# A change to a kernel

A Trainium2 kernel in raw Bass. Each change is traced through the code before it is run; then its result is given, and at the end why.

## The inputs

From the reference program:

~~~python
D_MODEL = 2048
BATCH = 1
SEQ = 512
DEPTH = 1
DEC_BATCH = 8
DEC_SEQ = 8
PAST_LEN = 2048
PAGE_SIZE = 128
ATT_WIDTH = D_MODEL // 2
SSM_WIDTH = D_MODEL - ATT_WIDTH
HEAD_DIM = 128
N_ATT_HEADS = ATT_WIDTH // HEAD_DIM
SSM_GROUP = 16
N_SSM_GROUPS = SSM_WIDTH // SSM_GROUP
SSM_STATE = 64
D_FF = 4 * D_MODEL
Q_BLOCK = 128
ALPHA = (2 * DEPTH) ** 0.25
BETA = (8 * DEPTH) ** -0.25
LN_EPS = 1e-5
N_MOD = 6
IN_COLS = 3 * ATT_WIDTH + N_ATT_HEADS + SSM_WIDTH
SCALE = HEAD_DIM ** -0.5
FORGET_BIAS_LO = 2.0
FORGET_BIAS_HI = 10.0
kernel_name = "fox_s5_parallel_heads_deepnorm_adaln_step"
~~~

The reference program's inputs, by name, type and shape:

~~~text
x_prompt: float32 [1, 512, 2048]
x_sample: float32 [8, 8, 2048]
c_prompt: float32 [1, 2048]
c_sample: float32 [8, 2048]
cache_k: float32 [1, 160, 128, 8, 128]
cache_v: float32 [1, 160, 128, 8, 128]
cache_logf: float32 [1, 160, 128, 8]
state_ssm_re: float32 [1, 8, 64, 64]
state_ssm_im: float32 [1, 8, 64, 64]
page_table: int32 [8, 16]
w_ada: float32 [1, 2048, 12288]
b_ada: float32 [1, 12288]
w_in: float32 [1, 2048, 4104]
b_f: float32 [1, 8]
w_o: float32 [1, 2048, 2048]
a_re: float32 [1, 64, 64]
a_im: float32 [1, 64, 64]
log_dt: float32 [1, 64]
b_re: float32 [1, 64, 64, 16]
b_im: float32 [1, 64, 64, 16]
c_re: float32 [1, 64, 16, 64]
c_im: float32 [1, 64, 16, 64]
d_skip: float32 [1, 64, 16]
w_glu: float32 [1, 64, 16, 32]
b_glu: float32 [1, 64, 32]
ln1_g: float32 [1, 2048]
ln1_b: float32 [1, 2048]
w_up: float32 [1, 2048, 8192]
w_down: float32 [1, 8192, 2048]
ln2_g: float32 [1, 2048]
ln2_b: float32 [1, 2048]
~~~

## The kernel

This version passes the check below. Parts that the changes do not touch are left out, as marked.

~~~python
import math
from contextlib import ExitStack
import concourse.bass as bass
from concourse import mybir
ALU = mybir.AluOpType
ACT = mybir.ActivationFunctionType
AX = mybir.AxisListType
F32 = mybir.dt.float32
F32R = mybir.dt.float32r
I32 = mybir.dt.int32
P = 128
D = 2048
KC = D // P
SEQ = 512
NB = 8
# ... lines 16 to 21 left out
AW = H * DH
# ... lines 23 to 25 left out
G = 64
GC = 16
NST = 64
T = 8
NCH = SEQ // T
NJ = NCH + NB
GP = G // 2
# ... lines 33 to 48 left out
CW = 512
# ... lines 50 to 61 left out
def program(nc, a, o):
    with ExitStack() as ctx:
        base = 16512
        end = 229368
        def at(name, shape, off, dt=F32):
            n = 4
            for s in shape[1:]:
                n *= s
            assert base + off + n <= end, (name, base + off + n, end)
            return nc.alloc_sbuf_tensor_at(name, shape, dt, offset=base + off)
# ... lines 72 to 78 stand in the diff
                  "d_const": ("hsel", 1), "totl": ("lf_e", 1), "offs": ("f_acc", 1), "D": ("lg", 1),
                  "D_out": ("v_out", 64), "exp": ("p_T", 32), "pt_t": ("p_t", 32), "pt_ev": ("kout", 8),
                  "o_n": ("kturn", 8), "o_T": ("tokT", 3), "o_ev": ("lfT", 1), "z2": ("lfo", 1),
                  "mix_hi": ("X_re", 16), "mix_lo": ("X_im", 16), "mix_lo_v": ("silu", 1), "x1": ("X_t", 16), "r_hi": ("X_T", 16),
                  "r_lo": ("s_acc", 16), "r_sq": ("S_ev", 16), "y_row": ("y_acc", 16), "y_out": ("gelu", 16),
                  "y_acc2": ("glu", 16)}
# ... lines 85 to 88 left out
        def S(name):
            if name in REUSED:
                name = REUSED[name][0]
            if name not in sems:
                sems[name] = ctx.enter_context(nc.semaphore(name))
            return sems[name]
# ... lines 95 to 102 left out
        W0 = 20224
        ident = const("ident", [P, P])
# ... lines 105 to 121 left out
        m8 = const("m8", [P, T])
        assert pos[0] <= W0, pos[0]
        SL = GK * CW * 4
        raw = [at(f"raw{i}", [P, GK, CW], W0 + i * SL) for i in range(NR)]
        whi = [at(f"whi{i}", [P, GK, CW], W0 + (NR + i) * SL, F32R) for i in range(NW)]
        wlo = [at(f"wlo{i}", [P, GK, CW], W0 + (NR + NW + i) * SL, F32R) for i in range(NW)]
        adr = [at(f"adr{i}", [P, GK, CW], W0 + (NR + 2 * NW + i) * SL) for i in range(3)]
        X0 = W0 + (NR + 2 * NW + 3) * SL
# ... lines 130 to 132 left out
        R0 = X0 + 73728
        ps = [ctx.enter_context(nc.psum_tensor(f"ps{i}", [P, 512], F32)) for i in range(8)]
# ... lines 135 to 141 left out
        u_d = scratch("u_d", (AW, T, NJ))
# ... lines 143 to 153 left out
        ust = at("ust", [P, 4, T, NCH], R0 + 53248)
# ... lines 155 to 186 left out
        def pe_chunk(e, c, g0, gl0, kinds, nk, hi, lo, sm, free, after=None, need=None):
# ... lines 188 to 218 left out
        def norm_dve(e, own, name, src, t, wait, rnd=0, dst=None, st=None):
# ... lines 220 to 242 left out
        def turn_pe(e, name, src, t, rnd=0):
            e.wait_ge(S(name + "_xn"), TILES * rnd + t + 1)
            for i, (tt, q) in enumerate(GROUPS):
# ... lines 246 to 250 left out
                if t < NT:
                    for b in range(4):
                        mm = nc.tensor.transpose(acc[:, b * P:b * P + P],
                                                 src[:, (4 * q + b) * P:(4 * q + b + 1) * P], ident[:, :])
                else:
                    for b in range(8):
                        mm = nc.tensor.transpose(acc[:, b * NS:b * NS + NS],
                                                 src[0:NS, (8 * q + b) * P:(8 * q + b + 1) * P], ident[0:NS, 0:NS])
# ... lines 259 to 270 left out
        def modulate(e, own, j):
# ... lines 272 to 281 left out
            sc = modT[:, KC + 4 * j:KC + 4 * j + 4, 1:1 + NB].unsqueeze(3).to_broadcast(shape)
            sh = modT[:, ks, 1:1 + NB].unsqueeze(3).to_broadcast(shape)
            own(nc.vector.tensor_tensor(v, v, sc, ALU.mult))
            nc.vector.tensor_tensor(v, v, sh, ALU.add).then_inc(S("m_val"), 1)
# ... lines 286 to 303 left out
        def turn_dve(e, own, name, t, shift):
            for i, (tt, q) in enumerate(GROUPS):
# ... lines 306 to 318 left out
                else:
# ... lines 320 to 323 left out
                    sh = modT[:, shift * KC + 8 * q:shift * KC + 8 * q + 8, 1:1 + NB]
                    own(nc.vector.tensor_tensor(vv, ps[i % 2][:, :].rearrange("p (k b q) -> p k b q", k=8, b=NB),
                                                sc.unsqueeze(3).to_broadcast(shape), ALU.mult))
                    nc.vector.tensor_tensor(vv, vv, sh.unsqueeze(3).to_broadcast(shape),
# ... lines 328 to 375 left out
        def gate_prompt(half, cs):
            return gate_d[half, 0:1, cs].to_broadcast([P, cs.stop - cs.start])
        def gate_sample(half, cs):
            return gate_d[half, 1:1 + NB, cs].unsqueeze(1).to_broadcast([NB, NQ, cs.stop - cs.start])
        def ada_evac(e, own, ev):
            kind, m = ev
            i = gate_index(m)
            if kind == "turn":
# ... lines 384 to 387 left out
                nc.vector.tensor_tensor(m4, m4, badaT[:, 4 * m:4 * m + 4].unsqueeze(2).to_broadcast([P, 4, 9]),
# ... lines 389 to 394 left out
        def ada_event_pe(e, ev):
            kind, m = ev
            i = gate_index(m)
            if kind == "turn":
# ... lines 399 to 403 left out
                for b in range(4):
                    mm = nc.tensor.transpose(ps[7][:, b * P:b * P + P], gpart[m % 2][:, b * P:b * P + P], ident[:, :])
# ... lines 406 to 408 left out
            for b in range(4):
                mm = nc.tensor.transpose(ps[7][0:1 + NB, b * P:b * P + P], modT[:, 4 * m + b, :], ident[:, :])
# ... lines 411 to 440 left out
        def p_sp(e):
# ... lines 442 to 445 left out
            for i, src in enumerate([qs_d, o["k_sample"][0].rearrange("b q h d -> (b q) (h d)"), us_d]):
                e.dma_start(tok[:, i, :], src).then_inc(S("tok_in"), 16)
            e.dma_start(vs[:, :], o["v_sample"][0].rearrange("b q h d -> (b q) (h d)")).then_inc(S("tok_in"), 16)
            e.wait_ge(S("ust_out"), 128)
            for i, n in enumerate(["a_re", "a_im"]):
# ... lines 451 to 466 stand in the diff
                e.dma_start(u_d[k * P:k * P + P, :, NCH:NJ], usb[:, k, :, :]).then_inc(S("usb_out"), 16)
            e.wait_ge(S("lfo"), 1)
            e.dma_start(o["logf_prompt"][0, 0].rearrange("(t p) h -> p t h", p=P), lfo[:, 0:NT, :]).then_inc(
                S("lf_out"), 16)
            e.dma_start(o["logf_sample"][0].rearrange("b q h -> (b q) h"), lfo[0:NS, NT, :]).then_inc(S("lf_out"), 16)
# ... lines 472 to 479 left out
        def p_pe(e):
            e.wait_ge(S("tok_in"), 64)
            ada_ready(e)
            for t in range(NT):
                e.wait_ge(S(f"out{t}"), len(PJ))
            e.wait_ge(S("csum"), len(PJ))
            for i in range(3):
                for b in range(8):
# ... lines 488 to 502 stand in the diff
                nc.tensor.transpose(ps[5][:, t * H:t * H + H], logf[:, t * P:t * P + P], ident[0:H, 0:H])
            nc.tensor.transpose(ps[5][0:NS, NT * H:NT * H + H], logf[:, SEQ:], ident[0:H, 0:H]).then_inc(S("lfT"), 1)
            for n in range(2 * NT):
                t, hh = n // 2, n % 2
                if n >= 2:
                    e.wait_ge(S("kout"), n - 1)
                for b in range(4):
                    mm = nc.tensor.transpose(ps[6 + n % 2][:, b * P:b * P + P],
                                             kT[:, 4 * hh + b, t * P:t * P + P], ident[:, :])
# ... lines 512 to 526 left out
            def turn(h):
                for i in range(NT):
# ... lines 529 to 532 left out
                    for k in range(i + 1):
                        mm = nc.tensor.transpose(ps[4 + i % 2][:, k * P:k * P + P], pb[h % 2][:, i, k * P:k * P + P],
                                                 ident[:, :])
# ... lines 536 to 594 left out
        def p_act(e):
# ... lines 596 to 602 left out
            def exps(h):
                if h >= 2:
                    e.wait_ge(S("p_t"), 4 * (h - 1))
                for i in range(NT):
# ... lines 607 to 609 left out
                    nc.scalar.activation(pb[h % 2][:, i, 0:w], ps[i][:, 0:w], ACT.Exp, bias=pmx[:, n:n + 1],
# ... lines 611 to 625 left out
        kpad_d = scratch("kpad_d", (G, GC, 15 * GC))
        zs_d = scratch("zs_d", (AW, T, NJ))
        GH = GP // 2
        Y = [at(f"Y{i}", [P, GP, T + 1, GC], W0 + 18432 * i) for i in range(2)]
        Sj = at("Sj", [P, NJ, 2, GP], W0 + 36864)
        ytmp = [at(f"ytmp{i}", [P, GH, T + 1, GC], W0 + 36864 + 9216 * i) for i in range(2)]
        expi = at("expi", [P, GP], W0 + 36864 + 8192, I32)
        Z = at("Z", [P, G, NJ], W0 + 36864)
        Hz = at("Hz", [P, GP, 2, 2, NJ], W0 + 55296)
        craw = at("craw", [P, 2, 4, P], W0 + 55296)
        Kst = at("Kst", [32, GP, T * GC], W0 + 59392)
        Kbd = at("Kbd", [P, 2, GP, 32], W0 + 75776)
        zt = at("zt", [P, 8, 112], W0 + 83968)
        U = at("U", [P, G, NJ], W0 + 92160)
        Xn = [at(f"Xn{i}", [P, 2, 2, T, GC], W0 + 110592 + 2048 * i) for i in range(2)]
# ... lines 641 to 648 stand in the diff
        cc = at("cc", [P, 2, GP, GC], R0 + 41472)
        Mb = [at(f"Mb{i}", [P, 8, P], R0 + 33280 + 4096 * i) for i in range(3)]
        P9 = at("P9", [P, T + 1, 2, GP], R0 + 49664)
        PR = at("PR", [P, 2, GP, T], R0 + 45568)
        hs = at("hs", [P, 2, NB, GP], R0 + 47616)
        prm = at("prm", [P, 16, GP], R0 + 51968)
# ... lines 655 to 663 stand in the diff
        eye16 = at("eye16", [32, GC], R0 + 60288)
# ... lines 665 to 676 stand in the diff
            e.wait_ge(S("k_out0"), 32)
            e.wait_ge(S("k_out1"), 32)
            e.wait_ge(S("lf_out"), 32)
            e.wait_ge(S("usb_out"), 128)
            e.wait_ge(S("ust_out"), 128)
            e.wait_ge(S("v_out"), 64)
        def s_sp(e):
            p_done(e)
            for i, n in enumerate(["state_ssm_re", "state_ssm_im"]):
                for k in range(2):
                    e.dma_start(h0r[:, i, k, :], a[n][0, 4 * k:4 * k + 4].rearrange(
                        "b (gp r) n -> (b gp) (r n)", r=2)).then_inc(S("prm_in"), 16)
            for i, n in enumerate(["b_re", "b_im"]):
                e.dma_start(bt[:, i, :, :], a[n][0].rearrange("(gp r) n c -> (r n) gp c", r=2)).then_inc(
                    S("bt_in"), 16)
# ... lines 692 to 697 left out
            for s in range(T):
                e.dma_start(U[s * GC:s * GC + GC, :, :], u_d.rearrange("(g c) s j -> s c g j", c=GC)[s]).then_inc(
                    S("U_in"), 16)
            e.wait_ge(S("zt"), 1)
            e.dma_start(kpad_d.rearrange("g c w -> (g c) w").rearrange("(p x) w -> p x w", p=P)[:, :, 0:112],
                        zt[:, :, :]).then_inc(S("k_out"), 16)
            e.wait_ge(S("K_ev"), 8)
            e.dma_start(kpad_d.rearrange("(gp r) c w -> (r c) gp w", r=2)[:, :, 112:240], Kst[:, :, :]).then_inc(
                S("k_out"), 16)
# ... lines 707 to 725 stand in the diff
                    e.dma_start(o[n + "_sample"][0, 4 * k:4 * k + 4].rearrange("b (gp r) n -> (b gp) (r n)", r=2),
# ... lines 727 to 745 stand in the diff
            mm.then_inc(S("prm_T"), 1)
            e.wait_ge(S("c_raw"), 256)
            for i in range(2):
                for k in range(4):
                    mm = nc.tensor.transpose(ps[2 + i][:, k * P:k * P + P], craw[:, i, k, :], ident[:, :])
# ... lines 751 to 763 left out
            e.wait_ge(S("U_in"), 128)
            e.wait_ge(S("s_prm"), 1)
            def turn(b):
                e.wait_ge(S("X_re"), b + 1)
                e.wait_ge(S("X_im"), b + 1)
                if b >= 2:
                    e.wait_ge(S("X_T"), b - 1)
                for q in range(2):
                    for i in range(2):
                        mm = nc.tensor.transpose(ps[6 + b % 2][:, (2 * q + i) * P:(2 * q + i + 1) * P],
                                                 Xn[b % 2][:, i, q, :, :].rearrange("p s c -> p (s c)"), ident[:, :])
                mm.then_inc(S("X_t"), 1)
            def inputs(b):
                e.wait_ge(S("X_T"), b + 1)
                if b >= 2:
                    e.wait_ge(S("S_ev"), b - 1)
                for q in range(2):
                    for i in range(2):
                        for r in range(2):
                            g = 2 * (2 * b + q) + r
                            mm = nc.tensor.matmul(ps[b % 2][r * 64:r * 64 + 64, (2 * q + i) * NJ:(2 * q + i + 1) * NJ],
                                                  XT[b % 2][:, 2 * q + i, r * 64:r * 64 + 64], U[:, g, :],
                                                  start=True, stop=True)
                mm.then_inc(S("s_acc"), 1)
            turn(0)
            for b in range(NX):
                if b + 1 < NX:
# ... lines 791 to 797 stand in the diff
                for q in range(4):
                    g = 4 * b + q
                    gp, r = g // 2, g % 2
                    acc = ps[2 + b % 4][:, q * NJ:q * NJ + NJ]
                    nc.tensor.matmul(acc, Mb[b // 2 % 3][:, g % 8, :], U[:, g, :], start=True, stop=False)
                    for i in range(2):
# ... lines 804 to 829 stand in the diff
            e.dma_start(pageid[:, :], a["page_table"].rearrange("b (k o) -> (b k) o", o=1)).then_inc(S("pageid"), 16)
            e.dma_start(pages[:, :], a["page_table"].rearrange("(o b) k -> o (b k)", o=1)).then_inc(S("pages_in"), 16)
            nc.gpsimd.memset(zt[:, :, :], 0.0).then_inc(S("zt"), 1)
            nc.gpsimd.memset(Kbd[:, :, :, :], 0.0).then_inc(S("Kbd0"), 1)
            e.wait_ge(S("s_prm"), 1)
            e.wait_ge(S("cc"), 1)
            for k in range(2):
                gs = slice(GH * k, GH * k + GH)
                sh = [P, GH, T + 1, GC]
                pr, pi = (P9[:, :, i, gs].rearrange("p t g -> p g t").unsqueeze(3).to_broadcast(sh) for i in (0, 1))
                cr, ci = (cc[:, i, gs, :].unsqueeze(2).to_broadcast(sh) for i in (0, 1))
# ... lines 841 to 844 left out
                e.wait_ge(S("Y_im"), k + 1)
            for b in range(NX):
                if b >= 2:
                    e.wait_ge(S("X_t"), b - 1)
                x_part(e, own, nc.gpsimd, xtmp2, b, 1).then_inc(S("X_im"), 1)
# ... lines 850 to 863 stand in the diff
            pr, pi = (PR[:, k, gs, :].unsqueeze(3).to_broadcast(sh) for k in (0, 1))
            br, bi = (bb[:, k, gs, :].unsqueeze(2).to_broadcast(sh) for k in (0, 1))
            x = Xn[b % 2][:, i, :, :, :]
            if b:
                e.wait_ge(S(("X_re", "X_im")[i]), b)
# ... lines 869 to 888 left out
        LR, LI = P9[:, 1, 0, :], P9[:, 1, 1, :]
        V = nc.vector
        def prm_rows(e):
            e.wait_ge(S("prm_T"), 1)
            nc.vector.tensor_copy(LDT[0:64], ps[0][0:64, 64:128].rearrange("p (g r) -> p g r", r=2)[:, :, 0])
# ... lines 894 to 900 stand in the diff
            exp_to(own, LDT, LDT)
            own(V.tensor_tensor(ARD, ARE, LDT, ALU.mult))
            own(V.tensor_tensor(ANG, AIM, LDT, ALU.mult))
            exp_to(own, MAG, ARD)
        def prm_angle(e, own):
# ... lines 906 to 939 left out
        def prm_powers(e, own):
            for k in range(2, T + 1):
                sh = [P, 2, GP]
                V.tensor_tensor(rt[:, 0], P9[:, k - 1], LR.unsqueeze(1).to_broadcast(sh), ALU.mult)
                own(V.tensor_tensor(rt[:, 1], P9[:, k - 1], LI.unsqueeze(1).to_broadcast(sh), ALU.mult))
                V.tensor_tensor(P9[:, k, 0], rt[:, 0, 0], rt[:, 1, 1], ALU.subtract)
                own(V.tensor_tensor(P9[:, k, 1], rt[:, 0, 1], rt[:, 1, 0], ALU.add))
        def s_dve(e):
# ... lines 948 to 958 left out
            e.wait_ge(S("bt_in"), 32)
            sh = [P, GP, GC]
            kr, ki = (x.unsqueeze(2).to_broadcast(sh) for x in (KRE, KIM))
            t512 = Sj[:, 0:8, :, :].rearrange("p a b c -> p (a b c)").rearrange("p (g c) -> p g c", g=GP)
# ... lines 963 to 967 left out
            own(V.tensor_copy(cc[:, 0], ps[2][:, :].rearrange("p (g c) -> p g c", g=GP)))
            V.tensor_scalar(cc[:, 1], ps[3][:, :].rearrange("p (g c) -> p g c", g=GP), -1.0, None, ALU.mult).then_inc(
# ... lines 970 to 972 left out
            for r in range(2):
                ins = V.tensor_copy(Kbd[r * 64:r * 64 + 64, :, :, r * GC:r * GC + GC], bb[r * 64:r * 64 + 64])
            ins.then_inc(S("Kbd"), 1)
            V.tensor_copy(dT[:, 0:1], d32[:, 0:1]).then_inc(S("s_prm"), 1)
            for k in range(2):
                gs = slice(GH * k, GH * k + GH)
                sh = [P, GH, T + 1, GC]
                pr, pi = (P9[:, :, i, gs].rearrange("p t g -> p g t").unsqueeze(3).to_broadcast(sh) for i in (0, 1))
                cr, ci = (cc[:, i, gs, :].unsqueeze(2).to_broadcast(sh) for i in (0, 1))
# ... lines 982 to 995 left out
            for b in range(8):
# ... lines 997 to 999 left out
                for q in range(4):
                    gp = 4 * b + q
                    ins = V.scalar_tensor_tensor(Kst[:, gp, 0:GC], eye16[:, :], d32[:, gp:gp + 1],
                                                 Kst[:, gp, 0:GC], ALU.mult, ALU.add)
                ins.then_inc(S("K_ev"), 1)
            for b in range(NX):
                if 1 < b + 1 < NX:
                    xs(b + 1)
                e.wait_ge(S("s_acc"), b + 1)
                V.tensor_copy(Sj[:, :, :, 2 * b:2 * b + 2].rearrange("p j i q -> p q i j"),
                              ps[b % 2][:, 0:4 * NJ].rearrange("p (q i j) -> p q i j", q=2, i=2)).then_inc(
                    S("S_ev"), 1)
            e.wait_ge(S("S_ev"), NX)
            own(V.memset(Hst[:, 0, :, :], 0.0))
            sh = [P, 2, GP]
            l8r, l8i = (P9[:, T, i, :].unsqueeze(1).to_broadcast(sh) for i in (0, 1))
# ... lines 1016 to 1019 left out
            HC = NCH // 2
            ev, od = (Sj[:, 0:NCH].rearrange("p (a b) i g -> p a b i g", b=2)[:, :, b] for b in (0, 1))
            full = [P, HC, GP]
            f8r, f8i = (P9[:, T, i, :].unsqueeze(1).to_broadcast(full) for i in (0, 1))
            tmp = Hst[:, 33:33 + HC]
# ... lines 1025 to 1033 left out
            l16r, l16i = (L16[:, i].unsqueeze(1).to_broadcast(sh) for i in (0, 1))
            for j in range(0, NCH, 2):
                V.tensor_tensor(rt[:, 0], Hst[:, j], l16r, ALU.mult)
                own(V.tensor_tensor(rt[:, 1], Hst[:, j], l16i, ALU.mult))
                own(V.tensor_tensor(rt[:, 0], rt[:, 0], Sj[:, j + 1], ALU.add))
                V.tensor_tensor(Hst[:, j + 2, 0], rt[:, 0, 0], rt[:, 1, 1], ALU.subtract)
                own(V.tensor_tensor(Hst[:, j + 2, 1], rt[:, 0, 1], rt[:, 1, 0], ALU.add))
            he, ho = (Hst[:, 0:NCH].rearrange("p (a b) i g -> p a b i g", b=2)[:, :, b] for b in (0, 1))
# ... lines 1042 to 1048 left out
            l8r, l8i = (P9[:, T, i, :].unsqueeze(1).to_broadcast([P, NB, GP]) for i in (0, 1))
            for i in range(2):
                own(V.tensor_tensor(hs[:, i], h0[:, i], l8r, ALU.mult))
            own(V.tensor_tensor(hs[:, 0], hs[:, 0], Sj[:, NCH:NJ, 0, :], ALU.add))
            own(V.tensor_tensor(hs[:, 1], hs[:, 1], Sj[:, NCH:NJ, 1, :], ALU.add))
            hw = prm[:, 0:8, :]
            own(V.tensor_tensor(hw, h0[:, 1], l8i, ALU.mult))
            own(V.tensor_tensor(hs[:, 0], hs[:, 0], hw, ALU.subtract))
            own(V.tensor_tensor(hw, h0[:, 0], l8i, ALU.mult))
            V.tensor_tensor(hs[:, 1], hs[:, 1], hw, ALU.add).then_inc(S("hs"), 1)
            e.wait_ge(S("Hz0"), 1)
            for i in range(2):
                for r in range(2):
                    rp = slice(r * 64, r * 64 + 64)
                    ins = V.tensor_copy(Hz[rp, :, i, r, NCH:NJ], h0[rp, i].rearrange("p b g -> p g b"))
                    if i == 0:
                        ins = V.tensor_copy(Hz[rp, :, i, r, 0:NCH], Hst[rp, 0:NCH, i, :].rearrange("p j g -> p g j"))
                if i == 0:
# ... lines 1067 to 1090 stand in the diff
                e.wait_ge(S("X_t"), b + 1)
                if b >= 2:
                    e.wait_ge(S("s_acc"), b - 1)
                nc.scalar.activation(XT[b % 2][:, :, :], ps[6 + b % 2][:, :].rearrange("p (q n) -> p q n", q=4),
                                     ACT.Copy).then_inc(S("X_T"), 1)
            e.wait_ge(S("hs"), 1)
            e.wait_ge(S("Hz0"), 1)
            for r in range(2):
# ... lines 1099 to 1111 stand in the diff
        PTB = [7, 5]
        KG = PAST // 512
        NG = NB * KG
        d_d = scratch("d_d", (NB * PAGES, H, PAGE))
        pg = [at(f"pg{i}", [P, AW], W0 + 4096 * i) for i in range(RING)]
        KT = [at(f"KT{i}", [P, H, 512], W0 + 49152 + 16384 * i) for i in range(2)]
        lfr = at("lfr", [P, PAGE, H], W0 + 65536)
        pre = at("pre", [P, H, PAGE], W0 + 69632)
        one = at("one", [P, PAGE], W0 + 73728)
        sc = [at(f"sc{i}", [P, 2, PAST + NQ], W0 + 81920 + 16448 * i) for i in range(2)]
        DZ = W0 + 114816
# ... lines 1123 to 1136 left out
        def s_done(e):
            e.wait_ge(S("glu"), 16)
# ... lines 1139 to 1148 left out
        def cache_pages(e, ns):
            loads = page_list()
            e.wait_ge(S("pages_in"), 16)
            for n in ns:
                cache, b, k, _ = loads[n]
                if n >= RING:
                    name, count = loads[n - RING][3]
                    e.wait_ge(S(name), B(name) + count)
                if k < PAGES:
                    c = b * PAGES + k
                    r = e.value_load(pages[0:1, c:c + 1], min_val=0, max_val=NPOOL - 1)
                    dst, src = pg[n % RING][:, :], a[cache][0][bass.ds(r, 1)].rearrange("o p h d -> (o p) (h d)")
                else:
                    dst, src = pg[n % RING][0:NQ, :], o["v_sample"][0, b].rearrange("q h d -> q (h d)")
# ... lines 1163 to 1169 stand in the diff
            s_done(e)
            e.wait_ge(S("pageid"), 16)
            e.indirect_dma_start(lfr[:, :, :].rearrange("p s h -> p (s h)"), None,
                                 a["cache_logf"][0].rearrange("n s h -> n (s h)"),
                                 bass.IndirectOffsetOnAxis(ap=pageid[:, 0:1], axis=0)).then_inc(S("lf_in"), 16)
            nc.gpsimd.memset(one[:, :], 1.0)
            for half in range(2):
                own(nc.gpsimd.tensor_copy(
                    sel[:, half, :].rearrange("h (j x) -> h j x", j=4),
                    ident[0:H, 4 * half:4 * half + 4].unsqueeze(2).to_broadcast([H, 4, 32])))
# ... lines 1180 to 1204 left out
        def d_pe(e):
            s_done(e)
            e.wait_ge(S("d_const"), B("d_const") + 1)
            e.wait_ge(S("glu"), 16)
# ... lines 1209 to 1213 left out
            def turn(i, pages_):
                for x in pages_:
                    e.wait_ge(S(f"page{x % RING}"), B(f"page{x % RING}") + 16 * (x // RING) + 16)
                for h in range(H):
# ... lines 1218 to 1220 left out
                    for k, x in enumerate(pages_):
                        mm = nc.tensor.transpose(ps[KTB[h % 4]][:, k * P:k * P + P], pg[x % RING][:, h * DH:h * DH + DH],
                                                 ident[:, :])
# ... lines 1224 to 1254 left out
            def values(b, xs):
# ... lines 1256 to 1262 left out
                def turn_p(k):
# ... lines 1264 to 1267 left out
                    for half in range(2):
                        c = half * P
                        mm = nc.tensor.transpose(ps[PTB[m % 2]][0:rows, c:c + P], sc[b % 2][:, half, k * P:k * P + rows],
                                                 ident[:, :])
                    mm.then_inc(S("pt_t"), 1)
                turn_p(0)
                for k in range(PAGES + 1):
# ... lines 1275 to 1280 left out
                    for half in range(2):
                        for j in range(4):
                            h = 4 * half + j
                            mm = nc.tensor.matmul(ps[2][32 * j:32 * j + NQ, half * P:half * P + P],
                                                  PT[m % 4][0:rows, half, j, :],
                                                  pg[x % RING][0:rows, h * DH:h * DH + DH], start=k == 0,
# ... lines 1287 to 1289 left out
                for half in range(2):
                    mm = nc.tensor.transpose(ps[7][:, half * P:half * P + P], outO[:, half, :], ident[:, :])
# ... lines 1292 to 1318 left out
                    nc.vector.tensor_copy(KT[i % 2][:, h, :], ps[KTB[h % 4]][:, :]).then_inc(S("kt_v"), 1)
                else:
                    nc.scalar.activation(KT[i % 2][:, h, :], ps[KTB[h % 4]][:, :], ACT.Copy).then_inc(S("kt_a"), 1)
        def d_act(e):
# ... lines 1323 to 1329 stand in the diff
                    kt_evac(e, i + 1, 0)
                e.wait_ge(S("s_done"), B("s_done") + i + 1)
                if b >= 2:
                    e.wait_ge(S("pt_t"), B("pt_t") + 17 * (b - 1))
                for half in range(2):
                    nc.scalar.activation(sc[b % 2][:, half, i % KG * 512:i % KG * 512 + 512],
                                         ps[3 + half][:, :], ACT.Copy).then_inc(S("s_cp"), 1)
                if i % KG == KG - 1:
                    e.wait_ge(S("s_cp"), B("s_cp") + 2 * i + 2)
                    e.wait_ge(S("mx"), B("mx") + b + 1)
                    for half in range(2):
# ... lines 1341 to 1347 stand in the diff
            V = nc.vector
            s_done(e)
            kt_evac(e, 0, 1)
            e.wait_ge(S("lf_in"), 16)
            e.wait_ge(S("d_const"), B("d_const") + 1)
# ... lines 1353 to 1355 left out
            e.wait_ge(S("gelu"), 16)
# ... lines 1357 to 1359 left out
            V.tensor_tensor(pre[:, :, :], offs[:, :].unsqueeze(2).to_broadcast([P, H, PAGE]), pre[:, :, :],
# ... lines 1361 to 1381 left out
            for i in range(NG):
# ... lines 1383 to 1390 left out
                if i % KG == KG - 1:
# ... lines 1392 to 1394 left out
                    V.tensor_tensor(sc[b % 2][:, :, PAST:PAST + NQ],
                                    ps[2][:, 256:272].rearrange("p (a t) -> p a t", a=2),
                                    cm8[:, :].unsqueeze(1).to_broadcast([P, 2, NQ]), ALU.add).then_inc(S("n_ev"), 1)
# ... lines 1398 to 1413 left out
        xn2 = [at(f"xn2_{i}", [P, D], W0 + 16384 + 8192 * i) for i in range(2)]
        AD0 = W0 + (NR + 2 * NW) * SL
# ... lines 1416 to 1434 left out
                chunk("down", 2, (f, n))
            if f + 2 < NF:
                chunk("up", 8, f + 2)
        RT = (3, 0, 1, 2)
        UP_END = max(ch[2] + ch[3] for ch in FN if ch[0] == "up")
# ... lines 1440 to 1446 stand in the diff
            rows = slice(q * GK * P, (q + 1) * GK * P)
            if kind == "o":
                return a["w_o"][0][rows, x * CW:x * CW + CW]
            if kind == "up":
                return a["w_up"][0][rows, x * CW:x * CW + CW]
# ... lines 1452 to 1472 left out
        def f_pool(e):
# ... lines 1474 to 1489 left out
            e.dma_start(grow[:, :], a["ln1_g"].to_broadcast([P, D])).then_inc(S("gb_in"), 16)
            e.dma_start(brow[:, :], a["ln1_b"].to_broadcast([P, D])).then_inc(S("gb_in"), 16)
# ... lines 1492 to 1497 left out
            def last_rows():
# ... lines 1499 to 1501 left out
                e.dma_start(grow2[:, :], a["ln2_g"].to_broadcast([P, D])).then_inc(S("last_in"), 16)
                e.dma_start(brow2[:, :], a["ln2_b"].to_broadcast([P, D])).then_inc(S("last_in"), 16)
# ... lines 1504 to 1521 left out
        def mix_part(i, lo):
            if i < 4:
# ... lines 1524 to 1527 left out
                return (dst.rearrange("p k (j t) -> p k j t", t=T),
                        zr[:, 4 * i - 8:4 * i - 4, :, 0:NCH].rearrange("p k t j -> p k j t"))
# ... lines 1530 to 1532 left out
            return (dst.rearrange("p k (b t) -> p k b t", t=T), zr[:, :, :, NCH:NJ].rearrange("p k t b -> p k b t"))
# ... lines 1534 to 1602 left out
        def f_pe(e):
# ... lines 1604 to 1617 left out
            def sample_turn(c):
# ... lines 1619 to 1621 left out
                for b in range(4):
                    mm = nc.tensor.transpose(ps[bank(0, cu)][:, b * NS:b * NS + NS], csu[:, b * P:b * P + P],
                                             ident[0:NS, 0:NS])
# ... lines 1625 to 1793 left out
        def _(e):
# ... lines 1795 to 1804 left out
            own(nc.gpsimd.memset(ident[:, :], 1.0))
            own(nc.gpsimd.affine_select(out=ident[:, :], in_=ident[:, :], compare_op=ALU.is_equal, fill=0.0,
# ... lines 1807 to 1816 left out
            own(nc.gpsimd.memset(m8[:, :], 1.0))
            own(nc.gpsimd.affine_select(out=m8[:, :], in_=m8[:, :], compare_op=ALU.is_ge, fill=0.0, base=0,
                                        pattern=[[-GC, T]], channel_multiplier=1))
            own(nc.gpsimd.affine_select(out=m8[:, :], in_=m8[:, :], compare_op=ALU.is_ge, fill=0.0, base=GC - 1,
                                        pattern=[[GC, T]], channel_multiplier=-1))
# ... lines 1822 to 1837 left out
            for c, (kind, col, half) in enumerate(PJ):
                hs = slice(half * CW, half * CW + CW)
# ... lines 1840 to 1842 left out
                e.dma_start(dst[:, hs], csum[c % 2][:, :]).then_inc(S(f"csum_out{c % 2}"), 16)
                if kind == "u":
                    for t in range(NT):
                        e.wait_ge(S(f"out{t}"), c + 1)
                        r0 = half * CW + t * P
                        e.dma_start(u_d[r0:r0 + P, :, 0:NCH], ust[:, t, :, :]).then_inc(S("ust_out"), 16)
# ... lines 1849 to 1929 left out
        def _(e):
            e.wait_ge(S("consts"), 1)
            e.wait_ge(S("silu"), 1)
            for k in range(KC):
                mm = nc.tensor.transpose(ps[6][:, k * 16:k * 16 + 9], crow[:, k * P:k * P + P], ident[0:9, 0:9])
            e.wait_ge(S("bada_in"), 16)
            mm = nc.tensor.transpose(ps[7][:, 0:96], badar[:, :], ident[0:96, 0:96])
            mm.then_inc(S("c_turn"), 1)
            e.wait_ge(S("scT"), 1)
            def ada_turn(n):
# ... lines 1940 to 1942 left out
                for b in range(4):
                    mm = nc.tensor.transpose(ps[2 + n % 2][:, b * P:b * P + P], gpart[n % 2][:, b * P:b * P + P],
                                             ident[:, :])
# ... lines 1946 to 1988 left out
        def _(e):
# ... lines 1990 to 2003 left out
            for n in range(ADA1):
# ... lines 2005 to 2008 left out
                nc.vector.tensor_tensor(m4, m4, badaT[:, 4 * n:4 * n + 4].unsqueeze(2).to_broadcast([P, 4, 9]),
# ... lines 2010 to 2057 left out
_OUT_SHAPES = [("y_prompt", (1, SEQ, D)), ("y_sample", (NB, NQ, D)),
               ("k_prompt", (1, 1, SEQ, H, DH)), ("v_prompt", (1, 1, SEQ, H, DH)), ("logf_prompt", (1, 1, SEQ, H)),
               ("ssm_re_prompt", (1, 1, G, NST)), ("ssm_im_prompt", (1, 1, G, NST)),
               ("k_sample", (1, NB, NQ, H, DH)), ("v_sample", (1, NB, NQ, H, DH)), ("logf_sample", (1, NB, NQ, H)),
               ("ssm_re_sample", (1, NB, G, NST)), ("ssm_im_sample", (1, NB, G, NST))]
# ... lines 2063 to 2077 left out
~~~

## The check

Each version is built for the chip and then run in the instruction-level simulator with its race detector on. The run must end, and the outputs must be finite and agree with the reference within bounds. A version can fail by a data race, a semaphore race, a deadlock, NaN or inf, wrong values, a read of memory that it has not written, or a refusal by the build. The simulator fills memory that was never written with NaN and refuses most reads of bytes that still belong to an earlier tile. The race detector takes semaphore waits and drains, with what follows from them, as order. Queue order serves between TensorE's matmuls and transposes, except in the row-tile case below; on another engine it does not order a compute instruction's write after an earlier compute instruction's read, whatever the distance. It also counts as data races, when nothing orders them, two engines on one PSUM bank and 32-partition quadrant, reads included; two matmuls from different row tiles of one tiling mode into one bank and quadrant; and two Pool instructions in which different Q7 cores both read or both write the same 16 partitions, the cores being counted from each operand's start partition. A wait on an engine's compute instruction covers its earlier compute instructions. Most reads of SBUF or PSUM bytes last written under another tensor's name are refused, padding included.

## Change 1, to the kernel above

~~~diff
--- before.py
+++ after.py
@@ -72,7 +72,7 @@
         REUSED = {"page0": ("ada_full0", 176), "page1": ("ada_full1", 176), "page2": ("ada_full2", 176),
                   "page3": ("adb_full0", 864), "page4": ("c_raw", 256), "page5": ("c_in", 32),
                   "page6": ("bada_in", 16), "page7": ("adb_full1", 848), "page8": ("bf_in", 16),
-                  "page9": ("U_in", 128), "page10": ("prm_in", 128), "page11": ("bt_in", 32),
+                  "page9": ("U_in", 128), "page10": ("prm_in", 160), "page11": ("bt_in", 32),
                   "kt_a": ("ada_g", 24), "kt_v": ("ada_m", 24), "kturn_d": ("ada_t", 24),
                   "page_used": ("ada_used", 192), "s_cp": ("p_exp", 32), "s_mx": ("p_mx", 32),
                   "s_done": ("p_s", 32), "n_acc": ("p_acc", 8), "n_ev": ("p_n", 32), "mx": ("lf_w", 1),
@@ -451,16 +451,16 @@
                 e.dma_start(prmr[:, i, :], a[n][0].rearrange("(gp r) n -> gp (r n)", r=2)).then_inc(S("prm_in"), 16)
             e.dma_start(ldi[:, :], a["log_dt"]).then_inc(S("prm_in"), 16)
             e.dma_start(d32i[:, :], a["d_skip"][0].rearrange("(gp r) c -> gp (r c)", r=2)).then_inc(S("prm_in"), 16)
-            e.dma_start(bgi[:, :, :], a["b_glu"][0].rearrange("g (h e) -> g h e", h=2)).then_inc(S("bg_in"), 16)
+            for i in range(2):
+                e.dma_start(bgi[:, i, :, :], a["b_glu"][0][:, i * GC:(i + 1) * GC].rearrange(
+                    "(k r) e -> k r e", k=8)).then_inc(S("prm_in"), 16)
         def p_pool(e):
             own = owns["pool"]
             e.wait_ge(S("w_used"), NGT)
             nc.gpsimd.tensor_copy(hsel[:, :, :], ident[0:H, 0:H].unsqueeze(2).to_broadcast([H, H, P])).then_inc(
                 S("hsel"), 1)
             ada_ready(e)
-            own(nc.gpsimd.tensor_tensor(eye16[:, :], ident[0:32, 0:16], ident[0:32, 16:32], ALU.add))
-            e.wait_ge(S("bg_in"), 16)
-            nc.gpsimd.tensor_copy(bgr[:, :, :, :], bgi[:, :, :].unsqueeze(2).to_broadcast([G, 2, T, GC])).then_inc(
+            nc.gpsimd.tensor_tensor(eye16[:, :], ident[0:32, 0:16], ident[0:32, 16:32], ALU.add).then_inc(
                 S("eye16"), 1)
             e.wait_ge(S("usb"), 1)
             for k in range(8):
@@ -488,15 +488,15 @@
                     mm = nc.tensor.transpose(ps[2 + i][:, b * 64:b * 64 + 64], tok[:, i, b * P:b * P + P],
                                              ident[0:64, 0:64])
                 mm.then_inc(S("tokT"), 1)
-            e.wait_ge(S("prm_in"), 64)
+            e.wait_ge(S("prm_in"), 96)
             e.wait_ge(S("eye16"), 1)
             for i in range(2):
                 nc.tensor.transpose(ps[0][:, i * 32:i * 32 + 32], prmr[:, i, :], ident[0:GP, 0:GP])
             nc.tensor.matmul(ps[0][:, 64:128], ones[:, :], ldi[:, :], start=True, stop=True)
             nc.tensor.transpose(ps[0][0:32, 256:288], d32i[:, :], ident[0:GP, 0:GP])
             for i in range(2):
-                mm = nc.tensor.transpose(ps[0][:, 128 + 64 * i:192 + 64 * i], bgr[:, i, :, :].rearrange("g t e -> g (t e)"),
-                                    ident[0:G, 0:G])
+                mm = nc.tensor.transpose(ps[0][:, 128 + 8 * i:136 + 8 * i], bgi[:, i, :, :].rearrange("k r e -> k (r e)"),
+                                    ident[0:8, 0:8])
             mm.then_inc(S("prm_T"), 1)
             e.wait_ge(S("fcum"), 1)
             for t in range(NT):
@@ -641,8 +641,8 @@
         XT = [at(f"XT{i}", [P, 4, P], W0 + 114688 + 2048 * i) for i in range(2)]
         xtmp = at("xtmp", [P, 2, T, GC], W0 + 118784)
         xtmp2 = at("xtmp2", [P, 2, T, GC], W0 + 119808)
-        bd = [at(f"bd{i}", [P, 2, T, GC], W0 + 120832 + 1024 * i) for i in range(2)]
-        wrep = at("wrep", [P, G, 2 * GC], W0 + 110592)
+        wbd = at("wbd", [P, 8, 2, P], W0 + 110592)
+        zg = at("zg", [P, 8, T * NJ], W0 + 92160)
         Hst = at("Hst", [P, NCH + 1, 2, GP], R0 + 16384)
         bb = at("bb", [P, 2, GP, GC], R0 + 33280)
         bt = at("bt", [P, 2, GP, GC], R0 + 37376)
@@ -655,9 +655,8 @@
         rt = at("rt", [P, 2, 2, GP], R0 + 54016)
         prmr = at("prmr", [GP, 2, P], R0 + 54528)
         h0 = at("h0", [P, 2, NB, GP], R0 + 56064)
-        bgr = at("bgr", [G, 2, T, GC], R0 + 58112)
-        bgi = at("bgi", [G, 2, GC], R0 + 59136)
-        bgT = at("bgT", [P, 2, G], R0 + 59264)
+        bgi = at("bgi", [8, 2, 8, GC], R0 + 58112)
+        bgT = at("bgT", [P, 2, 8], R0 + 59264)
         d32 = at("d32", [32, GP], R0 + 59776)
         d32i = at("d32i", [GP, 32], R0 + 59904)
         ldi = at("ldi", [1, G], R0 + 60032)
@@ -665,12 +664,10 @@
         dT = at("dT", [32, GC], R0 + 60352)
         L16 = at("L16", [P, 2, GP], R0 + 60416)
         h0r = at("h0r", [P, 2, 2, P], R0 + 16384)
-        hout = at("hout", [P, 2, 3, P], R0 + 37376)
-        gl1 = [at(f"gl1_{i}", [P, 4, NJ], W0 + 55296 + 1152 * i) for i in range(2)]
-        gl2 = [at(f"gl2_{i}", [P, 4, NJ], W0 + 57600 + 1152 * i) for i in range(2)]
-        Zo = at("Zo", [P, G, NJ], W0 + 92160)
+        hout = at("hout", [P, 2, 3, P], W0 + 118784)
         zr = at("zr", [P, 8, T, NJ], R0 + 16384)
         NX = GP // 2
+        GLN = T * NJ // 2
         def p_done(e):
             e.wait_ge(S("p_o"), H)
             e.wait_ge(S("tok_ev"), 2)
@@ -707,19 +704,39 @@
             e.wait_ge(S("k_out"), 32)
             e.wait_ge(S("X_re"), NX)
             e.wait_ge(S("X_im"), NX)
+            def z_store(q):
+                e.wait_ge(S("gelu"), 4 * q + 4)
+                for t in range(T):
+                    e.dma_start(zs_d[256 * q:256 * q + 256].rearrange("(g e) t j -> t e g j", e=GC)[t],
+                                Z[t * GC:t * GC + GC, 16 * q:16 * q + 16, :]).then_inc(S("z_out"), 16)
+            def z_load(q):
+                e.wait_ge(S("z_out"), 128 * q + 128)
+                e.wait_ge(S("y_acc"), 4 * q + 4)
+                e.dma_start(zg[:, 2 * q:2 * q + 2, :], zs_d[256 * q:256 * q + 256].rearrange(
+                    "(k f) t j -> f k (t j)", f=P)).then_inc(S("zg_in"), 16)
             for b in range(8):
                 if b >= 3:
                     e.wait_ge(S("y_acc"), 2 * (b - 2))
+                if b == 6:
+                    z_load(0)
                 for s in range(T):
                     w = (T - 1 - s) * GC
                     e.dma_start(Mb[b % 3][s * GC:s * GC + GC, :, :],
                                 kpad_d[8 * b:8 * b + 8, :, w:w + P].rearrange("g c w -> c g w")).then_inc(
                         S(f"M_in{b % 3}"), 16)
                 if b == 2:
-                    e.wait_ge(S("s_acc"), NX)
-                    for t in range(T):
-                        e.dma_start(wrep[t * GC:t * GC + GC, :, :], a["w_glu"][0].rearrange("g c e -> c g e")).then_inc(
-                            S("wrep"), 16)
+                    e.wait_ge(S("wbd0"), 1)
+                    for r in range(8):
+                        for i in range(2):
+                            e.dma_start(wbd[r * GC:r * GC + GC, :, i, r * GC:r * GC + GC],
+                                        a["w_glu"][0][:, :, i * GC:(i + 1) * GC].rearrange(
+                                            "(k r) c e -> r c k e", r=8)[r]).then_inc(S("wbd"), 16)
+                if b == 4:
+                    z_store(0)
+                if b == 6:
+                    z_store(1)
+            z_load(1)
+            z_store(2)
             e.wait_ge(S("h_out"), 3)
             for i, n in enumerate(["ssm_re", "ssm_im"]):
                 for k in range(2):
@@ -727,19 +744,16 @@
                                 hout[:, i, k, :]).then_inc(S("st_out"), 16)
                 e.dma_start(o[n + "_prompt"][0, 0].rearrange("(gp r) n -> gp (r n)", r=2),
                             hout[0:GP, i, 2, :]).then_inc(S("st_out"), 16)
+            z_load(2)
+            z_store(3)
+            z_load(3)
+            e.wait_ge(S("y_acc"), 16)
+            e.wait_ge(S("zg_in"), 64)
+            cache_pages(e, range(9))
             e.wait_ge(S("st_out"), 96)
-            e.wait_ge(S("y_acc"), 16)
-            cache_pages(e, range(9))
-            e.wait_ge(S("glu"), 16)
-            for t in range(T):
-                e.dma_start(zs_d.rearrange("(g e) t j -> t e g j", e=GC)[t], Zo[t * GC:t * GC + GC, :, :]).then_inc(
-                    S("z_out"), 16)
-            e.wait_ge(S("z_out"), 128)
-            e.dma_start(zr[:, :, :, :].rearrange("p k t j -> p k (t j)"),
-                        zs_d.rearrange("(k f) t j -> f k (t j)", f=P)).then_inc(S("zr_in"), 16)
         def s_pe(e):
             p_done(e)
-            e.wait_ge(S("prm_in"), 128)
+            e.wait_ge(S("prm_in"), 160)
             for i in range(2):
                 for k in range(2):
                     mm = nc.tensor.transpose(ps[1][:, (2 * i + k) * P:(2 * i + k + 1) * P], h0r[:, i, k, :], ident[:, :])
@@ -791,7 +805,15 @@
                     turn(b + 1)
                 inputs(b)
             e.wait_ge(S("Hz"), 3)
-            for b in range(16):
+            e.wait_ge(S("hs"), 1)
+            e.wait_ge(S("S_ev"), NX)
+            for i in range(2):
+                for k in range(2):
+                    nc.tensor.transpose(ps[0][:, (2 * i + k) * P:(2 * i + k + 1) * P],
+                                        hs[:, i, 4 * k:4 * k + 4, :].rearrange("p b g -> p (b g)"), ident[:, :])
+                mm = nc.tensor.transpose(ps[1][0:GP, i * P:i * P + P], Hst[:, NCH, i, :], ident[:, :])
+            mm.then_inc(S("h_T"), 1)
+            def outputs(b):
                 e.wait_ge(S(f"M_in{b // 2 % 3}"), 128 * (b // 6) + 128)
                 if b >= 4:
                     e.wait_ge(S("gelu"), b - 3)
@@ -804,26 +826,24 @@
                         mm = nc.tensor.matmul(acc, Y[i][:, gp, 1:T + 1, :], Hz[:, gp, i, r, :], start=False,
                                               stop=i == 1)
                 mm.then_inc(S("y_acc"), 1)
-            e.wait_ge(S("hs"), 1)
-            e.wait_ge(S("S_ev"), NX)
-            for i in range(2):
-                for k in range(2):
-                    nc.tensor.transpose(ps[0][:, (2 * i + k) * P:(2 * i + k + 1) * P],
-                                        hs[:, i, 4 * k:4 * k + 4, :].rearrange("p b g -> p (b g)"), ident[:, :])
-                mm = nc.tensor.transpose(ps[1][0:GP, i * P:i * P + P], Hst[:, NCH, i, :], ident[:, :])
-            mm.then_inc(S("h_T"), 1)
-            e.wait_ge(S("gelu"), 16)
+            def gates(q):
+                e.wait_ge(S("zg_in"), 16 * q + 16)
+                if q == 0:
+                    e.wait_ge(S("wbd"), 256)
+                    e.wait_ge(S("h_out"), 3)
+                for n in range(4 * q, 4 * q + 4):
+                    k, half = n // 2, n % 2
+                    if n >= 2:
+                        e.wait_ge(S("glu"), n - 1)
+                    for i in range(2):
+                        mm = nc.tensor.matmul(ps[6 * (n % 2) + i][:, 0:GLN], wbd[:, k, i, :],
+                                              zg[:, k, half * GLN:half * GLN + GLN], start=True, stop=True)
+                    mm.then_inc(S("glu_acc"), 1)
             for b in range(16):
-                if b >= 3:
-                    e.wait_ge(S("glu"), b - 2)
-                for q in range(4):
-                    g = 4 * b + q
-                    e.wait_ge(S("bd"), g + 1)
-                    for i in range(2):
-                        mm = nc.tensor.matmul(ps[2 + 2 * (b % 3) + i][:, q * NJ:q * NJ + NJ],
-                                              bd[g % 2][:, i, :, :].rearrange("p t e -> p (t e)"), Z[:, g, :],
-                                              start=True, stop=True)
-                    mm.then_inc(S("bd_used"), 1)
+                outputs(b)
+                if b % 4 == 3 and b >= 7:
+                    gates(b // 4 - 1)
+            gates(3)
         def s_pool(e):
             own = owns["pool"]
             p_done(e)
@@ -850,14 +870,8 @@
             e.wait_ge(S("K_acc"), 8)
             e.wait_ge(S("k_out"), 32)
             nc.gpsimd.memset(Hz[:, :, :, :, :], 0.0).then_inc(S("Hz0"), 1)
-            e.wait_ge(S("wrep"), 128)
-            for g in range(G):
-                if g >= 2:
-                    e.wait_ge(S("bd_used"), g - 1)
-                nc.gpsimd.tensor_tensor(
-                    bd[g % 2][:, :, :, :],
-                    wrep[:, g, :].rearrange("p (h e) -> p h e", h=2).unsqueeze(2).to_broadcast([P, 2, T, GC]),
-                    m8[:, :].unsqueeze(1).unsqueeze(3).to_broadcast([P, 2, T, GC]), ALU.mult).then_inc(S("bd"), 1)
+            e.wait_ge(S("s_acc"), NX)
+            nc.gpsimd.memset(wbd[:, :, :, :], 0.0).then_inc(S("wbd0"), 1)
         def x_part(e, own, eng, tmp, b, i):
             gs = slice(2 * b, 2 * b + 2)
             sh = [P, 2, T, GC]
@@ -894,7 +908,7 @@
             nc.vector.tensor_copy(LDT[64:128], ps[0][64:128, 64:128].rearrange("p (g r) -> p g r", r=2)[:, :, 1])
             nc.vector.tensor_copy(ARE, ps[0][:, 0:32])
             nc.vector.tensor_copy(AIM, ps[0][:, 32:64])
-            nc.vector.tensor_copy(bgT[:, :, :], ps[0][:, 128:256].rearrange("p (h g) -> p h g", h=2))
+            nc.vector.tensor_copy(bgT[:, :, :], ps[0][:, 128:144].rearrange("p (h k) -> p h k", h=2))
             nc.vector.tensor_copy(d32[:, :], ps[0][0:32, 256:288]).then_inc(S("prm_ev"), 1)
         def prm_exp(e, own):
             e.wait_ge(S("prm_ev"), 1)
@@ -1067,24 +1081,19 @@
                     ins.then_inc(S("Hz_a"), 1)
             ins.then_inc(S("Hz"), 1)
             e.wait_ge(S("h_T"), 1)
-            e.wait_ge(S("y_acc"), 16)
+            e.wait_ge(S("X_im"), NX)
             V.tensor_copy(hout[:, :, 0:2, :], ps[0][:, :].rearrange("p (i k n) -> p i k n", i=2, k=2)).then_inc(
                 S("h_out"), 1)
             V.tensor_copy(hout[0:GP, :, 2, :], ps[1][0:GP, 0:2 * P].rearrange("p (i n) -> p i n", i=2)).then_inc(
                 S("h_out"), 2)
-            e.wait_ge(S("gelu"), 16)
-            sh = [P, 4, NJ]
-            for b in range(16):
-                bv, bg = (bgT[:, i, 4 * b:4 * b + 4].unsqueeze(2).to_broadcast(sh) for i in (0, 1))
-                e.wait_ge(S("bd_used"), 4 * b + 4)
-                pv, pg = (ps[2 + 2 * (b % 3) + i][:, 0:4 * NJ].rearrange("p (g j) -> p g j", g=4) for i in (0, 1))
-                if b >= 2:
-                    e.wait_ge(S("glu"), b - 1)
-                V.tensor_tensor(gl2[b % 2][:, :, :], pg, bg, ALU.add).then_inc(S("gl_g"), 1)
-                own(V.tensor_tensor(gl1[b % 2][:, :, :], pv, bv, ALU.add))
-                e.wait_ge(S("sig"), b + 1)
-                V.tensor_tensor(Zo[:, 4 * b:4 * b + 4, :], gl1[b % 2][:, :, :], gl2[b % 2][:, :, :],
-                                ALU.mult).then_inc(S("glu"), 1)
+            for n in range(16):
+                if n == 12:
+                    e.wait_ge(S("y_acc"), 16)
+                k, half = n // 2, n % 2
+                z = zr[:, k, :, :].rearrange("p t j -> p (t j)")[:, half * GLN:half * GLN + GLN]
+                e.wait_ge(S("sig"), n + 1)
+                V.scalar_tensor_tensor(z, ps[6 * (n % 2)][:, 0:GLN], bgT[:, 0, k:k + 1], z, ALU.add,
+                                       ALU.mult).then_inc(S("glu"), 1)
         def s_act(e):
             p_done(e)
             for b in range(NX):
@@ -1099,13 +1108,22 @@
                 rp = slice(r * 64, r * 64 + 64)
                 nc.scalar.activation(Hz[rp, :, 1, r, 0:NCH], Hst[rp, 0:NCH, 1, :].rearrange("p j g -> p g j"),
                                      ACT.Copy).then_inc(S("Hz"), 1)
+            def sigmoids(q):
+                if q == 0:
+                    e.wait_ge(S("h_out"), 3)
+                for n in range(4 * q, 4 * q + 4):
+                    k, half = n // 2, n % 2
+                    z = zr[:, k, :, :].rearrange("p t j -> p (t j)")[:, half * GLN:half * GLN + GLN]
+                    e.wait_ge(S("glu_acc"), n + 1)
+                    nc.scalar.activation(z, ps[6 * (n % 2) + 1][:, 0:GLN], ACT.Sigmoid,
+                                         bias=bgT[:, 1, k:k + 1]).then_inc(S("sig"), 1)
             for b in range(16):
                 e.wait_ge(S("y_acc"), b + 1)
                 nc.scalar.activation(Z[:, 4 * b:4 * b + 4, :], ps[2 + b % 4][:, 0:4 * NJ].rearrange(
                     "p (g j) -> p g j", g=4), ACT.Gelu_apprx_tanh).then_inc(S("gelu"), 1)
-            for b in range(16):
-                e.wait_ge(S("gl_g"), b + 1)
-                nc.scalar.activation(gl2[b % 2][:, :, :], gl2[b % 2][:, :, :], ACT.Sigmoid).then_inc(S("sig"), 1)
+                if b % 4 == 3 and b >= 7:
+                    sigmoids(b // 4 - 1)
+            sigmoids(3)
         NPOOL = a["cache_k"].shape[1]
         RING = 12
         KTB = [0, 1, 5, 6]
@@ -1163,7 +1181,7 @@
                 e.dma_start(dst, src).then_inc(S(f"page{n % RING}"), 16)
         def d_sp(e):
             s_done(e)
-            e.wait_ge(S("bd_used"), G)
+            e.wait_ge(S("z_out"), 512)
             cache_pages(e, range(9, len(page_list())))
         def d_pool(e):
             own = owns["pool"]
@@ -1323,7 +1341,6 @@
             s_done(e)
             kt_evac(e, 0, 0)
             e.wait_ge(S("D_out"), B("D_out") + 16)
-            e.wait_ge(S("z_out"), 128)
             for i in range(NG):
                 b = i // KG
                 if i + 1 < NG:
@@ -1341,7 +1358,7 @@
                         nc.scalar.activation(sc[b % 2][:, half, :], sc[b % 2][:, half, :], ACT.Exp,
                                              bias=nmx[:, b % 2, half:half + 1],
                                              accum_out=lsum[:, b % 2, half:half + 1]).then_inc(S("exp"), 1)
-            e.wait_ge(S("zr_in"), 16)
+            e.wait_ge(S("glu"), 16)
             mix_high(e, range(4))
         def d_dve(e):
             own = owns["dve"]
@@ -1440,7 +1457,7 @@
         TURN_AT = {ch[2] + ch[3] + 3: ch[4] for ch in FN if ch[0] == "up"}
         AFTER_UP = {ch[1] + 1: ch for ch in FN if ch[0] == "up"}
         def d_done(e):
-            e.wait_ge(S("zr_in"), 16)
+            e.wait_ge(S("glu"), 16)
             e.wait_ge(S("o_ev"), B("o_ev") + NB)
             e.wait_ge(S("d_lo"), NB)
         def weight_src(kind, q, x):
~~~

### Trace

**Step 1. Diff inventory.**
- REUSED: `page10` base 128 → 160.
- p_sp: `bg_in` load replaced by two `bgi` loads on `prm_in`.
- p_pool: `bgr` broadcast dropped, `eye16` increments directly.
- p_pe: `prm_in` 96; bias transposes into ps[0] columns 128:144.
- Buffers: `bd`, `wrep`, `bgr`, `gl1`, `gl2`, `Zo` removed; `wbd` at W0+110592, `zg` at W0+92160, `hout` moved to W0+118784, `bgi`/`bgT` resized, `GLN`=288.
- s_sp: `z_store`/`z_load` interleaved with the Mb loads; `wbd` loads; new tail.
- s_pe: `prm_in` 160, state transposes moved before the outputs, `gates(q)` on banks 0, 1, 6, 7.
- s_pool: `wbd` memset replaces the 64 `bd` products.
- prm_rows, s_dve, s_act: new bias copy, in-place GLU, sigmoids.
- d_sp, d_act, d_done: waits on `z_out` 512 and `glu` 16 replace older ones.

**Step 2. prm_in and the bias.** Increments are 32 (prmr), 16 (ldi), 16 (d32i), 32 (bgi) = 96, then four `h0r` loads give 160. The h0r loads follow `p_done`, whose `p_o` wait has PE beyond its 96 wait. Base 160 matches. `bgi` is [8,2,8,16], transposed with `ident[0:8,0:8]` to [128,8]; columns 128:136 and 136:144 are copied as [P,2,8]. Row r*16+e, column k matches the new gate layout.

**Step 3. Buffer wbd.** 8·2·128·4 = 8192 bytes, W0+110592..118784, exactly Xn plus XT. The memset waits `s_acc` NX, after PE has read every Xn and XT. The loads wait `wbd0`; there are 8·2 = 16 of them, 256 in all, and gates(0) waits 256. Entry [r*16+c, k, i, r*16+e] holds w_glu[8k+r, c, 16i+e]; the rest is zero. That is a correct block diagonal.

**Step 4. zg over U.** Both are 18432 bytes. z_load(q) writes 4608 bytes at q·4608, which is U for g=16q..16q+15. Those groups belong to outputs 4q..4q+3, and `e.wait_ge(S("y_acc"), 4 * q + 4)` precedes the load. Earlier readers in `inputs` are also behind it. No overlap hazard remains.

**Step 5. PSUM and zr.** Each gate output takes 288 fp32, 1152 bytes. Outputs use banks 2..5, gates 0/1 and 6/7. Banks 0/1 last held the state transposes, read by DVE; gates(0) waits `h_out` 3. Banks 6/7 were read by the X_T copies, which PE waited for. For n≥2, `glu` n-1 frees the pair, and its DVE instruction itself followed `sig`. ACT reads bank 1/7 while DVE reads 0/6, so banks differ. zr covers R0+16384..34816: Hst is finished by h_out 3, and the part over Mb0 (k=7) is written in sigmoids(3), after every output matmul.

**Step 6. hout.** 3072 bytes, W0+118784..121856, over xtmp and xtmp2. The DVE write follows `h_T` (PE had waited every X_re, covering xtmp) and `X_im` NX (covering xtmp2). Its later overwrite depends on the left-out rest of `s_done` and the left-out addresses; nothing can be concluded there.

**Step 7. Can the queues block?** SP at b=2 needs `wbd0`, reachable without further Mb loads. z_store(0) at b=4 needs gelu 4, from Mb loads 0 and 1. At b=6, y_acc 8 uses loads 0..3, then z_load(0) has its 128 from z_store(0). gates(0) follows outputs(7) and needs zg_in 16; ACT reaches sigmoids(0) after gelu 8. At b=7, y_acc 10 comes after gates(0). gates(1) after outputs(11) needs z_load(1), issued after the loop. outputs(12..15) use loads 6 and 7, already issued. gates(3) needs z_load(3), behind gelu 16. No cycle.

**Step 8. z_out counts.** Each store adds 128. z_load(0) waits 128 before z_store(1) is issued; z_load(1) waits 256 before z_store(2); z_load(2) waits 384 before z_store(3). No later store can contribute to an earlier threshold.

**Step 9. zg_in counts, first trip.** Does the same hold for `zg_in`, where each load adds 16 and gates(q) waits 16q+16? For z_load(1), SP has passed `y_acc` 10 at b=7. Increment 10 comes from outputs(9), which PE runs after gates(0) and its zg_in 16 wait. So z_load(1) cannot help meet 16.

**Step 10. zg_in, middle trip.** z_load(2) is issued after gelu 12 (z_store(2)), h_out 3, z_out 384 and y_acc 12. Increment 12 of y_acc comes from outputs(11), immediately *before* gates(1), which then does `e.wait_ge(S("zg_in"), 32)`. Gelu 12 comes before sigmoids(1) on ACT. SP never waits for zg_in 32 in between. z_load(1) and z_load(2) can therefore both be in flight while PE waits for 32. The Trainium skill's DMA page says a DMA is spread over up to 16 engines, each posting +1, that completion is not FIFO per issuing engine, and that two in-flight DMAs sharing a semaphore can satisfy a threshold before the earlier one has landed. The threshold 32 can be met by, say, 15 parts of z_load(1) and one of z_load(2).

**Step 11. zg_in, last trips.** z_load(3) waits gelu 16 and y_acc 16. PE does gates(2) with zg_in 48 only after outputs(15), and ACT does gelu 13..16 after sigmoids(1), not sigmoids(2). Neither z_load(2) nor gates(2) is ordered before z_load(3). The same ambiguity holds for 48. The last threshold, 64, is a full total and clean.

**Step 12. Remaining handovers.** Y is free at y_acc 16 before pages 0..8. Pages 9..11 lie over Z; d_sp waits z_out 512. KT over Z's end and sc over zg are behind `glu` 16, which follows glu_acc, zg_in and so z_out. mix_high reading zr after `glu` 16 is ordered.

**Step 13. Weighing.** Values, shapes and progress look right. The fault is at zg_in 32: increments of two unordered DMAs can meet one wait, and nothing printed separates them. In an ordinary timeline z_load(1) should land well before z_load(2), so values would likely be right; a detector working from order should still report it. It would appear as a semaphore race rather than a data race, the threshold itself being ambiguous. The forecast is C, with some doubt over how strictly same-queue DMA increments are judged and over hout's unseen successor.

Verdict before the run: it fails with a semaphore race (chance of passing: 36 in 100).

### Result

The version passed the check. It also gave the right result on a Trainium2 chip.

## Why change 1 passed

A near version failed with a data race:

~~~text
RaceCondition: Single-core race (core 0)
READ(pg10_178) without proper synchronization with prior op WRITE(pg10_178) that updates prm_in to 224, but this READ only waited on prm_in >= 208. The prior op is SDMA packets on HWDGE queue of SP (qSPDynamicHW) engines 0,1,2,3,4,5,6,7,8,9,10,11,12,13,14,15 (#478 on engine 0).
Prior Instruction I-1675 :  SP DMACopy out=[dt.float32@pg10_178_set:[[1024, 128], [1, 1024]], R64[SP_bcreg0_lo:SP_bcreg0_hi]] in=[dt.float32@in_cache_v_set:R[SP_tmp_1673][[1024, 128], [1, 1024]], R64[SP_bcreg0_lo:SP_bcreg0_hi]] queue=qSPDynamicHW mode=Copy oob_is_err=True cce_op=AluOpType.bypass single_packet=False ant_dge_precooked=True  update:S[prm_in]+=16
[cut]
~~~

From that version to this one:

~~~diff
--- before.py
+++ after.py
@@ -73,5 +73,5 @@
                   "page3": ("adb_full0", 864), "page4": ("c_raw", 256), "page5": ("c_in", 32),
                   "page6": ("bada_in", 16), "page7": ("adb_full1", 848), "page8": ("bf_in", 16),
-                  "page9": ("U_in", 128), "page10": ("prm_in", 128), "page11": ("bt_in", 32),
+                  "page9": ("U_in", 128), "page10": ("prm_in", 160), "page11": ("bt_in", 32),
                   "kt_a": ("ada_g", 24), "kt_v": ("ada_m", 24), "kturn_d": ("ada_t", 24),
                   "page_used": ("ada_used", 192), "s_cp": ("p_exp", 32), "s_mx": ("p_mx", 32),
~~~

The easiest break was the reused semaphore `prm_in`. It now carries 32 (`prmr`) + 16 (`ldi`) + 16 (`d32i`) + 32 (`bgi`) + 64 (`h0r`) = 160 before page loads add to it. `"page10": ("prm_in", 160)` gives `B("page10")` that total. The near version kept 128: the fourth ring load's wait was 128+64=192, but its true full value is 160+64=224. At 208 only three loads are counted, while the fourth brings the count to 224. The message names these two counts: synchronization only up to 208 for the read, and a write to 224.

The shared count `zg_in` also holds. SP issues `z_load(1)`, `z_store(2)`, `z_load(2)`, and the last first waits for `z_out` 384. Each store DMA has slowest dim 16 on both sides, so it uses all 16 engines, as does the load. The Trainium skill's DMA page says the semaphore increment is a strongly ordered write that lands only after every earlier write from that engine. Full `z_out` 384 thus implies that `z_load(1)` and its increments landed. `z_out` 512 does the same for `z_load(2)` before `z_load(3)`. That the detector reasons this way is likely; no message shows it.

The trace in hindsight. Step 10 failed: "z_load(1) and z_load(2) can therefore both be in flight". It checked only whether SP waits for `zg_in` 32 and overlooked what the `z_out` 384 wait proves. `z_store(2)` is issued after `z_load(1)` on the same SP queue; with 16 engines on each side its strongly ordered increments follow that load's writes engine by engine. The order of the calls, `e.wait_ge(S("z_out"), 128 * q + 128)` and the 16-wide store slices showed this before the run. The page's warning about two DMAs sharing one semaphore applies when both are in flight, which this wait excludes. Step 11 is false likewise: "Neither z_load(2) nor gates(2) is ordered before z_load(3)" misses that `z_store(3)` and the `z_out` 512 wait order `z_load(2)` first. Step 13's semaphore race falls with them; the passing version does not have it. Step 2's total of 160 was right and closes the near version's fault.

To carry over. When added DMAs increment a semaphore that later code reuses, recount its base. When DMAs share a count, check whether a full wait on a later DMA of the same queue, spread over the same engines, already proves the earlier one landed.
